# A change to a kernel

A Trainium2 kernel in Tile. Each change is traced through the code before it is run; then its result is given, and at the end why.

## The inputs

From the reference program:

~~~python
D_MODEL = 2048
BATCH = 1
SEQ = 256
DEPTH = 2
GRID_W = 64
CTX_LEN = 256
EPS = 1e-6
NA_HEADS = 8
NA_HEAD_DIM = 128
WIN_R = 8
WIN_C = 16
MLA_HEADS = 8
MLA_Q_RANK = 512
MLA_KV_RANK = 512
MLA_NOPE_DIM = 128
MLA_ROPE_DIM = 64
MLA_V_DIM = 128
MLA_SCALE = (MLA_NOPE_DIM + MLA_ROPE_DIM) ** -0.5
Q_BLOCK = 128
ROPE_BASE = 10000.0
DN_QK_HEADS = 16
DN_V_HEADS = 32
DN_K_DIM = 128
DN_V_DIM = 128
CONV_K = 5
CHUNK = 64
NA_WIDTH = NA_HEADS * NA_HEAD_DIM
MLA_WIDTH = MLA_HEADS * MLA_V_DIM
AB_MIX_WIDTH = NA_WIDTH + MLA_WIDTH
AB_SPLITS = (NA_WIDTH, NA_WIDTH, NA_WIDTH, MLA_Q_RANK, MLA_KV_RANK, MLA_ROPE_DIM, AB_MIX_WIDTH)
AB_IN_WIDTH = sum(AB_SPLITS)
DN_QK_WIDTH = DN_QK_HEADS * DN_K_DIM
DN_MIX_WIDTH = DN_V_HEADS * DN_V_DIM
DN_CONV_WIDTH = 2 * DN_QK_WIDTH + DN_MIX_WIDTH
DN_SPLITS = (DN_CONV_WIDTH, DN_MIX_WIDTH, 2 * DN_V_HEADS, 2 * DN_V_HEADS)
DN_IN_WIDTH = sum(DN_SPLITS)
F32 = jnp.float32
kernel_name = 'hybrid_na_mla_gdn_prefix_trunk'
def setup_inputs(seed: int = 0) -> dict:
    key = jax.random.key(seed)
    ks = iter(jax.random.split(key, 32))
    nrm = lambda shape, scale: jax.random.normal(next(ks), shape, F32) * scale
    ne, no = (DEPTH + 1) // 2, DEPTH // 2
    d = D_MODEL
    dt = jnp.exp(jax.random.uniform(next(ks), (no, 2, DN_V_HEADS), F32, minval=float(np.log(1e-3)), maxval=float(np.log(1e-1))))
    return {
        'x': nrm((BATCH, SEQ, d), 1.0),
        'c': nrm((BATCH, d), 1.0),
        'ctx': nrm((BATCH, CTX_LEN, d), 1.0),
        'c_ctx': nrm((d,), 1.0),
        'ab_w_mod': nrm((ne, d, 3 * d), d ** -0.5),
        'ab_b_mod': nrm((ne, 3 * d), 0.02),
        'ab_norm': 1.0 + nrm((ne, d), 0.1),
        'ab_w_in': nrm((ne, d, AB_IN_WIDTH), d ** -0.5),
        'ab_rpb': nrm((ne, NA_HEADS, 2 * WIN_R - 1, 2 * WIN_C - 1), 0.5),
        'ab_q_norm': 1.0 + nrm((ne, MLA_Q_RANK), 0.1),
        'ab_w_qb': nrm((ne, MLA_Q_RANK, MLA_HEADS * (MLA_NOPE_DIM + MLA_ROPE_DIM)), MLA_Q_RANK ** -0.5),
        'ab_kv_norm': 1.0 + nrm((ne, MLA_KV_RANK), 0.1),
        'ab_w_kvb': nrm((ne, MLA_KV_RANK, MLA_HEADS * (MLA_NOPE_DIM + MLA_V_DIM)), MLA_KV_RANK ** -0.5),
        'ab_w_out': nrm((ne, AB_MIX_WIDTH, d), AB_MIX_WIDTH ** -0.5),
        'dn_w_mod': nrm((no, d, 3 * d), d ** -0.5),
        'dn_b_mod': nrm((no, 3 * d), 0.02),
        'dn_norm': 1.0 + nrm((no, d), 0.1),
        'dn_w_in': nrm((no, d, DN_IN_WIDTH), d ** -0.5),
        'dn_conv': nrm((no, CONV_K, DN_CONV_WIDTH), CONV_K ** -0.5),
        'dn_a_log': jnp.log(jax.random.uniform(next(ks), (no, 2, DN_V_HEADS), F32, minval=1.0, maxval=16.0)),
        'dn_dt_bias': dt + jnp.log(-jnp.expm1(-dt)),
        'dn_o_norm': 1.0 + nrm((no, DN_V_DIM), 0.1),
        'dn_w_out': nrm((no, DN_MIX_WIDTH, d), DN_MIX_WIDTH ** -0.5),
        'final_norm': 1.0 + nrm((d,), 0.1),
    }
def setup_inputs(seed=0):
    import zlib
    import numpy as np
    out = dict(_drawn_inputs(seed))
    spreads = {}
    factors = {'ab_b_mod': 3.918,
     'ab_q_norm': 8.0,
     'ab_kv_norm': 4.017,
     'ab_rpb': 3.858,
     'dn_b_mod': 4.105}
    for name, (base, spread) in spreads.items():
        noise = np.random.default_rng([zlib.crc32(name.encode()), seed]).standard_normal(out[name].shape)
        drawn = base * np.exp(spread * noise) if base else spread * noise
        out[name] = __import__('jax').numpy.asarray(drawn.astype(out[name].dtype))
    for name, factor in factors.items():
        out[name] = (out[name] * factor).astype(out[name].dtype)
    return out
~~~

## The kernel

This version passes the check below. Parts that the changes do not touch are left out, as marked.

~~~python
import math
from contextlib import ExitStack, nullcontext
import concourse.bass as bass
import concourse.tile as tile
from concourse import mybir
from concourse._compat import with_exitstack
F32 = mybir.dt.float32
F32R = mybir.dt.float32r
AF = mybir.ActivationFunctionType
ALU = mybir.AluOpType
AX = mybir.AxisListType
PSUM = bass.MemoryType.PSUM
# ... lines 13 to 15 left out
T = 512
EPS = 1e-6
NA_SCALE = 128 ** -0.5
MLA_SCALE = 192 ** -0.5
NEG = -1.0e30
@with_exitstack
def trunk_kernel(ctx: ExitStack, tc: tile.TileContext, g):
    nc = tc.nc
    V, A, PE, P = nc.vector, nc.scalar, nc.tensor, nc.gpsimd
    const = ctx.enter_context(tc.tile_pool(name="const", bufs=1))
    wp = ctx.enter_context(tc.tile_pool(name="wp", bufs=2))
# ... lines 27 to 31 left out
    def scratch(name, shape):
        return dram.tile(shape, F32, name=name, tag=name)
    def cst(name, shape, src=None):
# ... lines 35 to 39 left out
    ident = cst("ident", [128, 128], g["ident"])
    ones = cst("ones", [128, 128])
# ... lines 42 to 55 left out
    def load_raw(src, n=1024):
# ... lines 57 to 59 left out
    def split(raw, m=1024):
        hi = wp.tile([128, 1024], F32R, name="whi", tag="whi", bufs=3)
        lo = wp.tile([128, 1024], F32R, name="wlo", tag="wlo", bufs=3)
# ... lines 63 to 65 left out
    def load_split(src, n=2048):
        return [split(load_raw(src[:, c:min(n, c + 1024)], min(1024, n - c)), min(1024, n - c))
                for c in range(0, n, 1024)]
    def dense(ps, w, off, kt, xh, xl, k0=0, sl=slice(0, T), first=True, last=True):
# ... lines 70 to 77 left out
    def dense2(ps, w, off, kt, x, k0=0, first=True, last=True):
# ... lines 79 to 98 left out
    def adaln(l, ps, pm, tp, order, bufs=3, after=None):
        wm, bmod, gain = ((g["ab_wm"], ab_bmod, ab_gain), (g["dn_wm"], dn_bmod, dn_gain))[l]
        for f0, n in order:
            ch, m = f0 // 4, 128 * n
            pmod = ps.tile([128, 512], F32, name="pmod", tag=pm[0], bufs=1)
            for kg in range(4):
                src = wm[ch, kg].rearrange("p (q c) -> p q c", q=4)[:, :, f0 % 4 * 128:f0 % 4 * 128 + m]
# ... lines 106 to 129 left out
            if 16 <= f0 < 32:
                f = slice(f0 - 16, f0 - 16 + n)
                V.tensor_scalar(Am[l][:, f, :], md, 1.0, None, op0=ALU.add)
                V.tensor_tensor(Am[l][:, f, :], Am[l][:, f, :], gain[:, f].unsqueeze(2).broadcast_to([128, n, 2]),
                                op=ALU.mult)
            yield
    def adaln_lanes(l, ps, pm, tp, chunks, after=None):
        wm, bmod, gain = ((g["ab_wm"], ab_bmod, ab_gain), (g["dn_wm"], dn_bmod, dn_gain))[l]
        for ch in chunks:
            acc = tp.tile([128, 2, 512], F32, name="lacc", tag="lacc", bufs=1)
            for kg in range(4):
                for i in range(2):
                    raw = tp.tile([128, 2, 512], F32, name="mraw", tag="mraw", bufs=3)
                    with tc.issue_after(after) if after else nullcontext():
                        nc.sync.dma_start(raw, wm[ch, kg].rearrange("p (q c) -> p q c", q=4)[:, 2 * i:2 * i + 2])
                    for q in range(2):
                        k = 4 * kg + 2 * i + q
                        for s in range(2):
                            if k == 0:
                                V.tensor_scalar(acc[:, s], raw[:, q], cond[:, k, s:s + 1], None, op0=ALU.mult)
                            else:
                                V.scalar_tensor_tensor(acc[:, s], raw[:, q], cond[:, k, s:s + 1], acc[:, s],
                                                       op0=ALU.mult, op1=ALU.add)
# ... lines 153 to 155 left out
            for j in range(4):
                for s in range(2):
                    PE.matmul(pt[:, j, s:s + 1], acc[:, s, j * 128:j * 128 + 128], ones[:, 0:1], start=True, stop=True)
            f = slice(4 * ch, 4 * ch + 4)
            md = mods[l][:, f]
            V.tensor_tensor(md, pt, bmod[:, f].unsqueeze(2).broadcast_to([128, 4, 2]), op=ALU.add)
            if 4 <= ch < 8:
                f = slice(4 * ch - 16, 4 * ch - 12)
                V.tensor_scalar(Am[l][:, f], md, 1.0, None, op0=ALU.add)
                V.tensor_tensor(Am[l][:, f], Am[l][:, f], gain[:, f].unsqueeze(2).broadcast_to([128, 4, 2]), op=ALU.mult)
# ... lines 166 to 170 left out
    def rstd_bcast(squares, nb, dim, ps, tag, tp, sq_tag="sq"):
        ss = ps.tile([128, 4], F32, name="ss", tag=tag, bufs=1)
        for tb in range(nb):
            for i, t in enumerate(squares[tb]):
                PE.matmul(ss[:, tb:tb + 1], t, ones[:, 0:1], start=i == 0, stop=i == len(squares[tb]) - 1)
        ms = tp.tile([128, 4], F32, name="ms", tag="ms")
        V.tensor_scalar(ms[:, :nb], ss[:, :nb], 1.0 / dim, EPS, op0=ALU.mult, op1=ALU.add)
        rs = tp.tile([128, 4], F32, name="rs", tag="rs")
        P.tensor_tensor(rs[:, :nb], ms[:, :nb], half[:, :nb], op=ALU.pow)
        dg = tp.tile([128, 4, 128], F32, name="dg", tag=sq_tag)
        rb = ps.tile([128, 512], F32, name="rb", tag=tag, bufs=1)
        for tb in range(nb):
            V.tensor_scalar(dg[:, tb], ident, rs[:, tb:tb + 1], None, op0=ALU.mult)
            PE.matmul(rb[:, tb * 128:(tb + 1) * 128], ones, dg[:, tb], start=True, stop=True)
# ... lines 185 to 187 left out
    def add_squares(acc, srcs, first, tp, n=T, sq_tag="sq", last=False):
# ... lines 189 to 195 left out
    def modulate(l, src, rb, hh, hl, tp, ks=range(KT)):
        for k in ks:
            h = tp.tile([128, T], F32, name="mh", tag="mh", bufs=3)
            for s in range(2):
                sl = slice(s * S, (s + 1) * S)
                shift = mods[l][:, k, s:s + 1]
                V.scalar_tensor_tensor(h[:, sl], src(k, s), Am[l][:, k, s:s + 1], rb[:, sl], op0=ALU.mult, op1=ALU.mult)
                A.activation(hh[:, k, sl], h[:, sl], AF.Identity, bias=shift)
                if k % 3 == 2:
                    V.scalar_tensor_tensor(hl[:, k, sl], h[:, sl], shift, hh[:, k, sl].bitcast(F32),
                                           op0=ALU.add, op1=ALU.subtract)
                else:
                    A.activation(h[:, sl], h[:, sl], AF.Identity, bias=shift)
            if k % 3 != 2:
                P.tensor_tensor(hl[:, k], h, hh[:, k].bitcast(F32), op=ALU.subtract)
# ... lines 211 to 214 left out
    x1d = scratch("x1d", [128, KT, S])
# ... lines 216 to 222 left out
    with tc.tile_pool(name="s0", bufs=2) as tp, tc.tile_pool(name="s0p", bufs=1, space=PSUM) as ps:
# ... lines 224 to 226 left out
        for j in range(0, KT, 4):
            for x, src in xs:
                nc.sync.dma_start(x[:, j:j + 4], src[:, j:j + 4])
        xq = tp.tile([128, 6, 4, S], F32, name="xq", tag="zs", bufs=1)
        sums = [xq[:, 0], xq[:, 1]]
        for j in range(0, KT, 4):
            for i, (x, _) in enumerate(xs):
                sq = xq[:, i if j == 0 else 2 + (j // 2 + i) % 4]
                A.activation(sq, x[:, j:j + 4], AF.Square)
                if j > 0:
                    V.tensor_tensor(sums[i], sums[i], sq, op=ALU.add)
        for t in sums:
            V.tensor_tensor(t[:, 0:2], t[:, 0:2], t[:, 2:4], op=ALU.add)
            V.tensor_tensor(t[:, 0], t[:, 0], t[:, 1], op=ALU.add)
        rb = rstd_bcast([b for t in sums for b in blocks_of(t[:, 0], n=S)], 4, D, ps, "pz3", tp)
# ... lines 242 to 255 left out
        for j, (k0, n) in enumerate(GROUPS):
            ahead = mods_of(j + 1) if j < end else iter(())
            for i in range(0, NS, 2):
# ... lines 259 to 262 left out
                for e in range(2):
                    if not own and j == 0:
                        A.copy(zs[:, i + e - NP], p[e])
# ... lines 266 to 275 left out
    with tc.tile_pool(name="ab", bufs=2, reuse_waits="tile") as tp, \
            tc.tile_pool(name="abp", bufs=2, space=PSUM, reuse_waits="tile") as ps:
        u, last_mm = NS, None
        mr = tc.alloc_tile_pool(name="mr", bufs=2)
        def later(pool, parts, after=None):
            for l, chunks, lanes in parts:
                if lanes:
                    yield from adaln_lanes(l, ps, "pm", pool, chunks, after)
                else:
                    yield from adaln(l, ps, ("pm", "pm"), pool, [(4 * ch, 4) for ch in chunks], after=after)
        ahead, pace = later(mr, ((0, range(8, 12), 1), (1, (0, 1), 1))), 1
        def unit(xh, xl, src=None):
            nonlocal u, last_mm
            if src is None:
                src = wab[u]
                u += 1
            p = mm_tile()
            for c in range(0, 2048, 1024):
                last_mm = dense(p, load_split(src[:, c:c + 1024], 1024), 0, 8, xh, xl, k0=c // 128, first=c == 0, last=c > 0)
# ... lines 295 to 300 left out
        def parts(src, name, n=T, scale=1.0, pool=None, bufs=1):
            t = (pool or tp).tile([128, 2, n], F32R, name=name, tag=name, bufs=bufs)
            both(t[:, 0], t[:, 1], src, scale)
            return t
        def both(hi, lo, src, scale=1.0):
            if scale == 1.0:
                A.copy(hi, src)
                V.tensor_tensor(lo, src, hi.bitcast(F32), op=ALU.subtract)
            else:
                A.mul(hi, src, scale)
                V.scalar_tensor_tensor(lo, src, scale, hi.bitcast(F32), op0=ALU.mult, op1=ALU.subtract)
        def product(ps, a, b, first, last):
            for i, (x, y) in enumerate(((0, 0), (0, 1), (1, 0))):
                PE.matmul(ps, a(x), b(y), start=first and i == 0, stop=last and i == 2)
        def attend(qT, kT, vT, h, bias=None, rope=None):
            pv = ps.tile([128, 4, 128], F32, name="pv", tag="tr", bufs=TR)
            for b in range(4):
                PE.transpose(pv[:, b], vT[:, b * 128:(b + 1) * 128], ident)
            vt = parts(pv.rearrange("p b d -> p (b d)"), "vt")
            po = ps.tile([128, T], F32, name="po", tag="st", bufs=1)
            for s in range(2):
                nk = 4 if s == 0 else 2
                c0 = 0 if s == 0 else S
                N = nk * 128
                PT = tp.tile([128, 2, 4, S], F32R, name="PT", tag="PT", bufs=1)
                for qb in range(2):
                    q0 = s * S + qb * 128
                    sp = ps.tile([128, T], F32, name="sp", tag="sp")
                    product(sp[:, :N], lambda i: qT[:, i, q0:q0 + 128], lambda i: kT[:, i, c0:T], True, rope is None)
                    if rope is not None:
                        qr, kr = rope
                        product(sp[:, :N], lambda i: qr[i][:, q0:q0 + 128], lambda i: kr[i][:, c0:T], False, True)
                    if s == 0 and bias is not None:
                        V.tensor_tensor(sp[:, :S], sp[:, :S], bias[:, qb], op=ALU.add)
                    mx = tp.tile([128, 1], F32, name="mx", tag="mx")
                    V.tensor_reduce(mx, sp[:, :N], axis=AX.X, op=ALU.max, negate=True)
                    pr = tp.tile([128, T], F32, name="pr", tag="pr")
                    sm = tp.tile([128, 1], F32, name="sm", tag="sm")
                    A.activation(pr[:, :N], sp[:, :N], AF.Exp, bias=mx, accum_out=sm)
                    rc = tp.tile([128, 1], F32, name="rc", tag="rc")
                    V.reciprocal(rc, sm)
                    V.tensor_scalar(pr[:, :N], pr[:, :N], rc, None, op0=ALU.mult)
                    pt = ps.tile([128, 4, 128], F32, name="pt", tag="tr", bufs=TR)
                    for b in range(nk):
                        PE.transpose(pt[:, b], pr[:, b * 128:(b + 1) * 128], ident)
                    qs = slice(qb * 128, (qb + 1) * 128)
                    both(PT[:, 0, :nk, qs], PT[:, 1, :nk, qs], pt[:, :nk])
                for b in range(nk):
                    c = (b if s == 0 else 2 + b) * 128
                    product(po[:, s * S:(s + 1) * S], lambda i: vt[:, i, c:c + 128], lambda i: PT[:, i, b],
                            b == 0, b == nk - 1)
                V.tensor_tensor(go[s][:, h], po[:, s * S:(s + 1) * S], go[s][:, h], op=ALU.mult)
        def keep(p, name):
            t = tp.tile([128, T], F32, name=name, tag=name, bufs=1)
            A.copy(t, p)
            return t
        def na_head(h):
            bias = tp.tile([128, 2, S], F32, name="bias", tag="bias")
            nc.sync.dma_start(bias, g["rpb"][h])
            qT = parts(unit(hh, hl), "qT", scale=NA_SCALE)
# ... lines 361 to 363 left out
        for h in range(7):
            attend(*na_head(h))
# ... lines 366 to 372 left out
        for i in range(2):
            qacc = rbl2[:, i]
            for j in range(4 * i, 4 * i + 4):
                A.copy(craw[:, j], unit(hh, hl))
                sq = add_squares(qacc, (craw[:, j],), j == 4 * i, tp, last=j == 4 * i + 3)
            rb = rstd_bcast(blocks_of(qacc, sq), 4, 512, ps, "pm", tp)
            V.tensor_copy(qacc, rb)
            rbl.append(qacc)
        krp = unit(hh, hl)
# ... lines 382 to 388 stand in the diff
            else:
                A.mul(out, p, scale)
            pp = ps.tile([128, S], F32, name="pp", tag="tr", bufs=TR)
            PE.matmul(pp, perm, out[:, :S], start=True, stop=True)
            t = tp.tile([128, S], F32, name="rtmp", tag="mtmp")
# ... lines 394 to 402 stand in the diff
        for i, gain in enumerate((q_gain, kv_gain)):
            for k in range(4):
                j = 4 * i + k
                V.scalar_tensor_tensor(craw[:, j], craw[:, j], gain[:, k:k + 1], rbl[i], op0=ALU.mult, op1=ALU.mult)
                A.copy(ch[:, j], craw[:, j])
                V.tensor_tensor(ch[:, 8 + j], craw[:, j], ch[:, j].bitcast(F32), op=ALU.subtract)
# ... lines 409 to 420 stand in the diff
            for j, (k0, name, sc) in enumerate(((0, "qT", MLA_SCALE), (4, "kT", 1.0), (4, "vT", 1.0))):
# ... lines 422 to 430 stand in the diff
        gx = parts_tile("gx")
        gh, gl = gx[:, 0], gx[:, 1]
        for k in range(KT):
            for s in range(2):
                sl = slice(s * S, (s + 1) * S)
                A.copy(gh[:, k, sl], go[s][:, k])
                V.tensor_tensor(gl[:, k, sl], go[s][:, k], gh[:, k, sl].bitcast(F32), op=ALU.subtract)
        x1 = [abx.tile([128, KT, S], F32, name="x1A", tag="xA"), abx.tile([128, KT, S], F32, name="x1B", tag="xB")]
        qacc = tp.tile([128, T], F32, name="qacc", tag="rope", bufs=1)
        for j in range(KT):
# ... lines 441 to 446 left out
            for s in range(2):
                sl = slice(s * S, (s + 1) * S)
                V.scalar_tensor_tensor(x1[s][:, j], p[:, sl], mods[0][:, 32 + j, s:s + 1], xr[:, sl],
                                       op0=ALU.mult, op1=ALU.add)
# ... lines 451 to 458 left out
        modulate(1, lambda k, s: x1[s][:, k], rb, hh, hl, tp)
        steps(ahead)
        mr.release()
    abx.release()
    dnp = ctx.enter_context(tc.tile_pool(name="dnp", bufs=1, reuse_waits="tile"))
    def dcst(name, shape, src=None):
        t = dnp.tile(shape, F32, name=name, tag=name)
# ... lines 466 to 473 stand in the diff
    egm = dcst("egm", [128, 2, 128])
    eglb = dcst("eglb", [128, 2, 2, 128])
    DW = g["dn_w"]
    U_BA, U_K, U_Q, U_Z, U_V = 0, 1, 17, 33, 65
    spk = [scratch(f"spk{i}", [128, 768]) for i in range(16)]
    spt = [scratch(f"spt{i}", [128, 1024]) for i in range(16)]
# ... lines 480 to 485 stand in the diff
        n = sl.stop - sl.start
        dense(p[:, :n], w, 0, KT, hh, hl, sl=sl)
        return p[:, :n]
    turn = {}
    def alt(name, shape):
        turn[name] = 1 - turn.get(name, 1)
        return vp.tile(shape, F32, name=name, tag=f"{name}{turn[name]}", bufs=1)
    def conv_begin(p, ch, out, x):
        x = x[:, :p.shape[-1]]
        A.copy(x, p)
        A.activation(out, p, AF.Copy, scale=taps[:, ch, 2:3])
        return x
    def conv_taps(x, ch, out, which):
        p3 = x.rearrange("p (s t) -> p s t", t=S)
        o3 = out.rearrange("p (s t) -> p s t", t=S)
        for t in which:
            d = t - 2
            i0, i1 = max(0, -d), S - max(0, d)
            V.scalar_tensor_tensor(o3[:, :, i0:i1], p3[:, :, i0 + d:i1 + d], taps[:, ch, t:t + 1], o3[:, :, i0:i1],
                                   op0=ALU.mult, op1=ALU.add)
    def pair(t):
        return slice(0, 4, 3) if t == 0 else slice(1, 3)
    def tile_act(dst, src, func, halves):
        for st in range(dst.shape[-1] // 128):
            d, c = dst[:, st * 128:(st + 1) * 128], src[:, st // 2 * S:st // 2 * S + S]
# ... lines 511 to 516 left out
    def by_pair(dst, src):
        A.copy(dst.rearrange("p s (h b i) -> p s b h i", h=2, b=2), src.rearrange("p s (b h i) -> p s b h i", b=2, h=2))
    def by_chunk(dst, src):
        for b in range(2):
            for h in range(2):
                nc.sync.dma_start(dst[64 * h + 32 * b:64 * h + 32 * b + 32], src[quad(b, h)])
    def quad(b, h):
        q = 2 * b + h
        return slice(32 * q, 32 * q + 32)
    FULL, XS = slice(0, T), slice(0, S)
    vp = ctx.enter_context(tc.tile_pool(name="vp", bufs=2, reuse_waits="tile"))
    def conv_silu(u, sl, ch, halves):
        return conv_of(dunit(u, sl), ch, halves)
    def conv_of(p, ch, halves):
        n = p.shape[-1]
        acc = vp.tile([128, T], F32, name="acc", tag="acc")[:, :n]
        conv_taps(conv_begin(p, ch, acc, alt("cin", [128, T])), ch, acc, (1, 3, 0, 4))
# ... lines 534 to 537 left out
    def project(u, p):
        for i in range(p.shape[-1] // 128):
            x = x_of[u].rearrange("p (c i) -> p c i", c=4)[:, pair(i % 2)]
            V.scalar_tensor_tensor(x, p[:, i * 128:i * 128 + 128].rearrange("p (h i) -> p h i", h=2),
                                   mods[1][:, 32 + u, 0:1], x, op0=ALU.mult, op1=ALU.add)
    with tc.tile_pool(name="dn", bufs=2, reuse_waits="tile") as tp, \
            tc.tile_pool(name="dnps", bufs=2, space=PSUM, reuse_waits="tile") as ps:
        gst = tp.tile([128, 2, 16, 4, 2], F32, name="gst", tag="QKm", bufs=1)
        km = tp.tile([128, 1024], F32, name="km", tag="kq0", bufs=1)
        bst = km[:, 0:256].rearrange("p (u a k s h) -> p u a k s h", u=8, a=2, k=2, s=4)
# ... lines 548 to 557 stand in the diff
        t2 = tp.tile([128, T], F32, name="t2", tag="rhs")
        nea = tp.tile([128, 1], F32, name="nea", tag="nea", bufs=1)
        hi = slice(64, 128)
        A.activation(bg[:64], p[:64], AF.Sigmoid)
        A.activation(t1[hi], p[hi], AF.Identity, bias=ad[hi, 1:2])
        A.activation(t2[hi], t1[hi], AF.Abs)
        A.activation(t2[hi], t2[hi], AF.Exp, scale=-1.0)
        A.activation(t2[hi], t2[hi], AF.Ln, bias=1.0)
        V.scalar_tensor_tensor(t1[hi], t1[hi], 0.0, t2[hi], op0=ALU.max, op1=ALU.add)
        A.activation(nea[hi], ad[hi, 0:1], AF.Exp)
        V.tensor_scalar(bg[hi], t1[hi], nea[hi], -1.0, op0=ALU.mult, op1=ALU.mult)
        pb = ps.tile([128, 4, 128], F32, name="pb", tag="ks")
        bgp = alt("ac2", [128, T])
        tile_act(bgp, bg, AF.Copy, True)
        for st in range(4):
            PE.transpose(pb[:, st], bgp[:, st * 128:(st + 1) * 128], ident)
        for d in range(2):
            V.tensor_copy(gst[:, d], pb[:, :, 64 + 32 * d:96 + 32 * d].rearrange("p s (k h) -> p k s h", h=2))
            bs = pb[:, :, 32 * d:32 * d + 32].rearrange("p s (u k h) -> p k u s h", k=2, h=2)
# ... lines 577 to 585 stand in the diff
                PE.matmul(pg[:, i], l, gfl[:, d], start=True, stop=True)
            for h in range(2):
                a = (d + h) % 2
                r = slice(64 * h, 64 * h + 64)
                A.activation(neg[r, a], pg[r, 0], AF.Exp)
                A.activation(egm[r, a], pg[r, 1], AF.Exp)
                A.activation(eglb[:, a, h], pg[:, 2 + h], AF.Exp)
        V.tensor_scalar(neg, neg, -1.0, None, op0=ALU.mult)
        NTs = {}
        def head(kh):
            sg, k2 = kh // 2, kh % 2
            nrm = tp.tile([128, 4], F32, name="nrm", tag="nrm")
# ... lines 598 to 603 stand in the diff
                PE.transpose(pt[:, st], ack[:, st * 128:(st + 1) * 128], ident)
            junk = tp.tile([128, 128], F32, name="junk", tag="qtok", bufs=1)
            for st in range(4):
                A.activation(junk, pt[:, st], AF.Square, accum_out=nrm[:, st:st + 1])
            acq = conv_of(pq, kh, False)
            sq = km[:, 512:768].rearrange("p (s t) -> p s t", s=2)
            A.activation(sq.rearrange("p s t -> p (s t)"), acq, AF.Square)
            yield
            ss = ps.tile([128, 2], F32, name="qss", tag="tr", bufs=1)
            for st in range(2):
                PE.matmul(ss[:, st:st + 1], sq[:, st], ones[:, 0:1], start=True, stop=True)
            V.tensor_scalar(qeps[:, kh], ss, 128 * EPS, 128 * EPS * EPS, op0=ALU.mult, op1=ALU.add)
            sp = tp.tile([128, 1792], F32, name="sp", tag="sp", bufs=1)
            kq = sp[:, 0:768].rearrange("p (s t) -> p s t", s=6)
            ktok = sp[:, 768:1280].rearrange("p (s t) -> p s t", s=4)
            AT = sp[:, 1280:1792].rearrange("p (a t h i) -> p a t h i", a=2, t=2, h=2)
            ak = ack.rearrange("p (s t) -> p s t", s=4)
            by_pair(kq[:, 0:2], ak[:, 0:2])
            by_pair(kq[:, 4:6], ak[:, 2:4])
            A.copy(kq[:, 2:4], acq.rearrange("p (s t) -> p s t", s=2))
            A.copy(ktok, pt)
            P.tensor_tensor(nrm, nrm, epsv, op=ALU.add)
# ... lines 626 to 641 stand in the diff
            kk = ps.tile([128, 4, 128], F32, name="kk", tag="kk", bufs=1)
            for st in range(4):
                kt = st if st < 2 else st + 2
                for b in range(2):
                    for h in range(2):
                        r, c, m = quad(b, h), slice(64 * h + 32 * b, 64 * h + 32 * b + 32), slice(64 * h, 64 * h + 64)
# ... lines 648 to 661 stand in the diff
            by_chunk(spt[kh], sp[:, 768:1792])
        def inverse(sg):
            NTu = NTs[sg].rearrange("p a k s h i -> p (a k s h) i")
            U = tp.tile([128, 2, 32, 64], F32, name="U", tag="U", bufs=1)
            X = tp.tile([128, 32, 32], F32, name="X", tag="X", bufs=1)
            L = tp.tile([128, 32, 32], F32, name="L", tag="L", bufs=1)
            P.memset(U[64:128, 0, 0:16, 0:32], 0.0)
            P.memset(U[0:64, 1, 16:32, 32:64], 0.0)
            for b in range(2):
                r = slice(64 * b, 64 * b + 64)
# ... lines 672 to 674 left out
            V.tensor_tensor(bt, bst[:, sg].rearrange("p a k s h -> p a (k s) h"),
                            kinv[:, 2 * sg:2 * sg + 2].rearrange("p k s -> p (k s)").unsqueeze(1).unsqueeze(3)
                            .broadcast_to([128, 2, 8, 2]), op=ALU.mult)
            bv = tp.tile([128, 32], F32, name="bv", tag="bv", bufs=1)
            V.transpose(bv, bt.rearrange("p a c h -> p (a c h)"))
            P.memset(X, 0.0)
            P.memset(X.rearrange("p i j -> p (i j)")[:, 0:1024:33], 1.0)
            for k in range(31):
                rows, cols = slice(k + 1, 32), slice(0, k + 1)
                n, m = 31 - k, k + 1
                o = tp.tile([128, 16 * 16], F32, name="outer", tag="outer")[:, :n * m].rearrange("p (n m) -> p n m", n=n)
                V.scalar_tensor_tensor(o, L[:, rows, k:k + 1].broadcast_to([128, n, m]), bv[:, k:k + 1],
                                       X[:, k:k + 1, cols].broadcast_to([128, n, m]), op0=ALU.mult, op1=ALU.mult)
                V.tensor_tensor(X[:, rows, cols], X[:, rows, cols], o, op=ALU.subtract)
                yield
            (V if sg == 7 else P).tensor_tensor(X, X, bv.unsqueeze(2).broadcast_to([128, 32, 32]), op=ALU.mult)
            for b in range(2):
                r, c = slice(64 * b, 64 * b + 64), slice(32 * b, 32 * b + 32)
                V.transpose(U[r, 0, :, c].rearrange("p u i -> p i u"), X[r])
                yield
                V.transpose(U[r, 1, :, c].rearrange("p u j -> p j u"), X[r].rearrange("p i j -> p j i"))
                yield
            lo, hi = slice(0, 32), slice(32, 64)
            def left(d):
                px = ps.tile([128, 16, 32], F32, name="px", tag="xu")
                for u in range(16):
                    for h in range(2):
                        r1, r2 = quad(0, h), quad(1, h)
                        PE.matmul(px[r2, u], NTu[r1, 16 * d + u, hi], U[r1, 1, 16 * d + u, lo], start=True, stop=True,
# ... lines 704 to 711 left out
            pu = [ps.tile([128, 16, 32], F32, name="pu", tag="xu") for _ in range(2)]
            for u in range(16):
                for d in range(2):
                    for h in range(2):
                        r2 = quad(1, h)
                        out = quad(0, h) if d == 0 else r2
                        ab = Xs[d][r2, u], U[r2, 0, 16 * d + u, hi]
                        PE.matmul(pu[d][out, u], ab[d], ab[1 - d], start=True, stop=True,
                                  tile_position=(r2.start, out.start))
            for d in range(2):
                out, off = (slice(0, 64), hi) if d == 0 else (slice(64, 128), lo)
                A.copy(U[out, d, 16 * d:16 * d + 16, off], pu[d][out])
# ... lines 724 to 761 left out
        def v_store(kh, j, pv):
            for st, t in enumerate(v_of[kh]):
                for i in range(2):
                    A.activation(t[:, i, j], pv[:, 2 * st + i], AF.Copy, scale=vnorm[:, kh, 2 * st + i:2 * st + i + 1])
        def values(kh):
            v_tiles(kh)
            for j in range(2):
                ac2 = conv_silu(U_V + 2 * kh + j, FULL, 32 + 2 * kh + j, False)
                pv = ps.tile([128, 4, 128], F32, name="pvv", tag="tr", bufs=1)
                for st in range(4):
                    PE.transpose(pv[:, st], ac2[:, st * 128:(st + 1) * 128], ident)
# ... lines 773 to 810 left out
        for n, tag, size in (("b", "NT0", 2048), ("c", "NT1", 2048), ("e", "U", 4096), ("f", "sp", 1792), ("g", "kq0", 1024),
# ... lines 812 to 815 left out
        for t in ubc + ubx + ab:
            P.memset(t, 0.0)
        zb = [ubx, ubc, ab]
        kq = [pair_of((("g", 0), ("g", 1)), [4, 128]),
              [tp.tile([128, 2, 128], F32, name="kq1", tag=t, bufs=1) for t in ("QKm", "qtok")]]
# ... lines 821 to 830 left out
        ksp = tp.tile([128, 2, 2, 2, 128], F32R, name="ksp", tag="X", bufs=1)
        vns = pair_of((("f", 6), ("h", 0)), [2, 128])
        def blocks(dst, src):
            nc.sync.dma_start(dst[0:64, :, :, 0:64], src[0:64])
            for a in range(2):
                nc.sync.dma_start(dst[64:128, a, :, 64:128], src[64:128, 1 - a])
# ... lines 837 to 851 left out
        def split_keys(o):
            h, l = ksp[:, o.s, 0], ksp[:, o.s, 1]
            A.copy(h, o.kt)
            P.tensor_tensor(l, o.kt, h.bitcast(F32), op=ALU.subtract)
        def step(o, n):
# ... lines 857 to 864 left out
            pks = ps.tile([128, 4, 128], F32, name="pks", tag=("xu", "kk")[s], bufs=2 - s)
            if not first:
                for i in range(2 - s):
                    for h in range(2):
                        r = slice(64 * h, 64 * h + 64)
                        PE.matmul(pks[r, 2 * i:2 * i + 2], o.kq[:, 2 * i + t, r], St[:, (h + a) % 2],
                                  start=True, stop=True, tile_position=(0, r.start))
                R = Rs[s]
                for e in range(2):
                    V.scalar_tensor_tensor(R[:, e], pks[:, e], neg[:, a, u0 + e:u0 + e + 1], o.v[:, t, e],
                                           op0=ALU.mult, op1=ALU.add)
            if s == 0 and n < 2:
                for e in range(2):
                    A.activation(o.ot[:, t, e], pks[:, 2 + e], AF.Copy, scale=neg[:, a, u0 + e:u0 + e + 1])
            yield
            ptr = ps.tile([128, 4, 128], F32, name="ptr", tag="ks")
            for e in range(2):
                PE.matmul(ptr[:, e], o.ub[:, a, t * 2 + e], R[:, e], start=True, stop=True)
            if not last:
                vs = vss[s]
                for e in range(2):
                    A.activation(vs[0][:, e], ptr[:, e], AF.Copy, scale=egm[:, a, u0 + e:u0 + e + 1])
            if s == 0:
                vn = vns[n % 2]
                A.copy(vn, ptr[:, 0:2])
            if not last:
                for e in range(2):
                    V.scalar_tensor_tensor(vs[1][:, e], ptr[:, e], egm[:, a, u0 + e:u0 + e + 1],
                                           vs[0][:, e].bitcast(F32), op0=ALU.mult, op1=ALU.subtract)
            yield
            if not last:
                p0 = pks[:, 2:4] if s == 1 else ps.tile([128, 2, 128], F32, name="psu", tag="xu")
                psu = [p0, ptr[:, 2:4]]
                for i, (x, y) in enumerate(((0, 0), (0, 1), (1, 0))):
                    for h in range(2):
                        r = slice(64 * h, 64 * h + 64)
                        PE.matmul(psu[h].rearrange("p h v -> p (h v)"), ksp[r, s, x, t],
                                  vs[y][r].rearrange("p h v -> p (h v)"), start=i == 0, stop=i == 2,
                                  tile_position=(64 * h, 0))
                for h in range(2):
                    d = (h + a) % 2
                    if first:
                        A.copy(St[:, d], psu[h])
                    else:
                        for e in range(2):
                            V.scalar_tensor_tensor(St[:, d, e], St[:, d, e], eglb[:, a, h, u0 + e:u0 + e + 1],
                                                   psu[h][:, e], op0=ALU.mult, op1=ALU.add)
# ... lines 912 to 954 left out
        def hi():
            j = len(wt)
            if j < len(W):
# ... lines 958 to 960 left out
                A.copy(h, raws[j])
                wt.append([h])
        def lo():
            j = len(wt) - 1
            if len(wt[j]) == 1:
                h = wt[j][0]
                w = wp.tile([128, 1024], F32R, name="wlo", tag="wlo", bufs=3)
                V.tensor_tensor(w, raws[j], h.bitcast(F32), op=ALU.subtract)
# ... lines 969 to 982 left out
        def value_unit(q):
            o = Unit()
            o.kh, o.j = 1 + q // 2, q % 2
            o.ch = 32 + 2 * o.kh + o.j
# ... lines 987 to 997 left out
        def gate(k, n, go=None):
# ... lines 999 to 1001 left out
            A.copy(gh[:, k:k + n], go)
            P.tensor_tensor(gl[:, k:k + n], go, gh[:, k:k + n].bitcast(F32), op=ALU.subtract)
# ... lines 1004 to 1026 left out
        order = tc.manual_schedule(engines={mybir.EngineType.PE, mybir.EngineType.DVE, mybir.EngineType.Activation})
        order.__enter__()
        hi(), lo()
# ... lines 1030 to 1034 left out
        for st in range(-2, 64 + LAG):
# ... lines 1036 to 1051 left out
            X = step(xs[j], m) if j >= 0 else nothing()
# ... lines 1053 to 1062 left out
            if prev is not None and st % 2 == 0:
                acc = vp.tile([128, T], F32, name="acc", tag="acc")
                x = conv_begin(prev.p, prev.ch, acc, vp.tile([128, T], F32, name="cin", tag="cin0", bufs=1))
# ... lines 1066 to 1070 left out
            take(X, 1)
            take(C, 1)
            hi()
            take(dn, cut[0])
            if prev is not None and st % 2 == 0:
                conv_taps(x, prev.ch, acc, (1, 3))
            if not vals:
                lo()
            if m < 2:
                take(fins, 1)
            take(X, 1)
            take(C, 1)
            if prev is not None and st % 2 == 1:
                pv = ps.tile([128, 4, 128], F32, name="pvv", tag="tr", bufs=1)
                for b in range(4):
                    PE.transpose(pv[:, b], ac2[:, b * 128:(b + 1) * 128], ident)
# ... lines 1087 to 1090 left out
            if not vals:
                hi()
            take(dn, cut[1])
            lo()
            take(X, 1)
            take(C, 1)
            take(dn, cut[2])
            take(X, 1)
            if x is not None and prev is not None and st % 2 == 0:
                conv_taps(x, prev.ch, acc, (0, 4))
# ... lines 1101 to 1121 left out
        for u in [v for e in range(KT - NE) for v in (e, NE + e)]:
            k0 = 24 if u < NE else 0
            w = load_split(g["dn_wo"][u][:, 128 * k0:], 4096 - 128 * k0)
            p = mm_tile() if i % 2 else ps.tile([128, T], F32, name="mm2", tag="ks")
# ... lines 1126 to 1135 left out
        for u in range(0, KT, 2):
            x = xp_of[u // 2]
            V.tensor_tensor(x, x, rb[:, :S].unsqueeze(1).broadcast_to([128, 2, S]), op=ALU.mult)
            (nc.sync, nc.scalar)[u // 2 % 2].dma_start(g["out"][:, u:u + 2], x)
def _layout(inputs):
    import numpy as np
    f = lambda n: np.ascontiguousarray(np.asarray(inputs[n]))
    r = {}
    def fm(a):
        return np.ascontiguousarray(a.T.reshape(-1, 128, a.shape[0]).transpose(1, 0, 2))
    def units(w, kt=None):
        K, C = w.shape
        return np.ascontiguousarray(w.reshape(K // 128, 128, C // 128, 128).transpose(2, 1, 0, 3)).reshape(C // 128, 128, K)
# ... lines 1149 to 1151 left out
    cond = np.empty((128, KT, 2), np.float32)
# ... lines 1153 to 1155 left out
    r["vecs"] = np.ascontiguousarray(np.concatenate(
        [vec(f("ab_norm")[0]), vec(f("dn_norm")[0]), vec(f("final_norm")), vec(f("ab_q_norm")[0]),
         vec(f("ab_kv_norm")[0]), vec(f("ab_b_mod")[0]), vec(f("dn_b_mod")[0]), vec(f("dn_o_norm")[0])], 1))
    for l, n in (("ab_wm", "ab_w_mod"), ("dn_wm", "dn_w_mod")):
        w = f(n)[0].reshape(4, 4, 128, 12, 512)
        r[l] = np.ascontiguousarray(w.transpose(3, 0, 2, 1, 4)).reshape(12, 4, 128, 2048)
    w = f("ab_w_in")[0]
    o = np.cumsum([0, 1024, 1024, 1024, 512, 512, 64, 2048])
    na = np.arange(3072).reshape(3, 8, 128).transpose(1, 0, 2).reshape(-1)
    kr = np.arange(o[5], o[6])
    cols = np.concatenate([np.arange(o[6], o[7]), na[:2688], np.arange(o[3], o[5]), kr, kr, na[2688:]])
    r["ab_w"] = units(w[:, cols])
    wq = f("ab_w_qb")[0].reshape(512, 8, 192)
    wkv = f("ab_w_kvb")[0].reshape(512, 8, 256)
    r["ab_wqr"] = np.ascontiguousarray(units(wq[:, :, 128:].reshape(512, 512)).transpose(1, 0, 2)).reshape(128, 2048)
    wb = np.concatenate([wq[:, :, :128], wkv], 2).reshape(512, 8 * 384)
    r["ab_wb"] = np.ascontiguousarray(units(wb).reshape(8, 3, 128, 512).transpose(0, 2, 1, 3)).reshape(8, 128, 1536)
    r["ab_wo"] = units(f("ab_w_out")[0])
    t = np.arange(256)
    row, col = t // 64, t % 64
    c0 = np.clip(col - 8, 0, 48)
# ... lines 1177 to 1180 left out
    rpp = np.concatenate([rp.reshape(8, -1), np.full((8, 1), NEG, np.float32)], 1)
    idx = np.where(inside, dr * 31 + np.clip(dc, 0, 30), 15 * 31)
    r["rpb"] = np.ascontiguousarray(rpp[:, idx].reshape(8, 2, 128, 256).transpose(0, 2, 1, 3))
    r["ident"] = np.eye(128, dtype=np.float32)
    p = np.arange(128)
    d = p % 64
    inv = (np.float32(10000.0) ** (-np.arange(16, dtype=np.float32) / np.float32(16))).astype(np.float32)
    pos = np.where((d < 32)[:, None], row[None, :], col[None, :]).astype(np.float32)
    ang = (pos * inv[d % 16][:, None]).astype(np.float32)
    sgn = np.where(d % 32 < 16, -1, 1).astype(np.float32)[:, None]
    perm = np.zeros((128, 128), np.float32)
    perm[p ^ 16, p] = 1
    r["ropet"] = np.concatenate([np.cos(ang).astype(np.float32), np.sin(ang).astype(np.float32) * sgn, perm], 1)
    w = f("dn_w_in")[0]
    cols = np.concatenate([np.arange(12288, 12416), np.arange(2048, 4096), np.arange(0, 2048),
                           np.arange(8192, 12288), np.arange(4096, 8192)])
    r["dn_w"] = units(w[:, cols])
    r["taps"] = np.ascontiguousarray(f("dn_conv")[0].reshape(5, 64, 128).transpose(2, 1, 0))
    ad = np.zeros((128, 2), np.float32)
    ad[64:, 0] = f("dn_a_log")[0].reshape(-1)
    ad[64:, 1] = f("dn_dt_bias")[0].reshape(-1)
    r["ad"] = ad
    r["dn_wo"] = units(f("dn_w_out")[0])
    p, j = np.arange(128)[:, None], np.arange(128)[None, :]
    h = lambda n: n % 64 // 32
    t = lambda n: n // 64 * 32 + n % 32
    hj, tj = j // 64, j % 64
    c = np.arange(64)[None, :]
# ... lines 1209 to 1217 stand in the diff
    import concourse.tile as _tile
    nc = _bacc.Bacc("TRN2", target_bir_lowering=False, num_devices=1)
    g = {n: nc.dram_tensor(n, a.shape, F32, kind="ExternalInput").ap() for n, a in arrays.items()}
    g["out"] = nc.dram_tensor("out", (128, KT, S), F32, kind="ExternalOutput").ap()
    with _tile.TileContext(nc, schedule_with_timeline_sim=True) as tc:
        trunk_kernel(tc, g)
    return nc
def kernel(**inputs):
    import numpy as np
# ... lines 1227 to 1230 left out
    o = np.asarray(r.results[0]["out"])
    return np.ascontiguousarray(o.transpose(2, 1, 0)).reshape(1, S, D)
~~~

## The check

Each version is built for the chip and then run in the instruction-level simulator with its race detector on. The run must end, and the outputs must be finite and agree with the reference within bounds. A version can fail by a data race, a semaphore race, a deadlock, NaN or inf, wrong values, a read of memory that it has not written, or a refusal by the build. The simulator fills memory that was never written with NaN and refuses most reads of bytes that still belong to an earlier tile. Tile gives a tile its slot at its first write; tiles of one tag take their slots in the order in which the code first writes them, while other ready work may be reordered; a deadlock over slots is found when the kernel is built. The race detector takes semaphore waits and drains, with what follows from them, as order. Queue order serves between TensorE's matmuls and transposes, except in the row-tile case below; on another engine it does not order a compute instruction's write after an earlier compute instruction's read, whatever the distance. It also counts as data races, when nothing orders them, two engines on one PSUM bank and 32-partition quadrant, reads included; two matmuls from different row tiles of one tiling mode into one bank and quadrant; and two Pool instructions in which different Q7 cores both read or both write the same 16 partitions, the cores being counted from each operand's start partition. A wait on an engine's compute instruction covers its earlier compute instructions. Most reads of SBUF or PSUM bytes last written under another tensor's name are refused, padding included.

## Change 1, to the kernel above

~~~diff
--- before.py
+++ after.py
@@ -382,7 +382,7 @@
         rt = tp.tile([128, 2 * S + 128], F32, name="ropet", tag="ropet", bufs=1)
         nc.scalar.dma_start(rt, g["ropet"])
         cosT, sinT, perm = rt[:, :S], rt[:, S:2 * S], rt[:, 2 * S:]
-        def roped(p, hi, lo, scale):
+        def roped(p, scale, parts_of):
             out = tp.tile([128, T], F32, name="rope", tag="rope", bufs=1)
             if scale == 1.0:
                 A.copy(out, p)
@@ -394,9 +394,10 @@
             V.tensor_tensor(t, pp, sinT, op=ALU.mult)
             V.tensor_tensor(out[:, :S], out[:, :S], cosT, op=ALU.mult)
             V.tensor_tensor(out[:, :S], out[:, :S], t, op=ALU.add)
-            both(hi, lo, out)
+            for r, hi, lo in parts_of:
+                both(hi, lo, out[r])
         kr = tp.tile([128, 2, T], F32R, name="kr", tag="kr", bufs=1)
-        roped(krp, kr[:, 0], kr[:, 1], 1.0)
+        roped(krp, 1.0, [(slice(0, 128), kr[:, 0], kr[:, 1])])
         na7 = na_head(7)
         cx = parts_tile("cx")
         ch, qr = cx[:, 0], cx[:, 1]
@@ -409,12 +410,16 @@
         cr.release()
         mr = tc.alloc_tile_pool(name="mr2", bufs=2, reuse_waits="tile")
         ahead = later(mr, ((1, (2, 3, 8), 0),))
+        rows = slice(0, 64), slice(64, 128)
         attend(*na7)
         w = load_split(g["ab_wqr"])
         for j in range(4):
             p = mm_tile()
             dense(p, w, j * 512, 4, ch, ch[:, 8:])
-            roped(p, qr[:, j], qr[:, 4 + j], MLA_SCALE)
+            for e in range(2):
+                A.activation(qr[rows[1 - e], 4 * j + 2 * e:4 * j + 2 * e + 2],
+                             ones[rows[1 - e], 0:1].unsqueeze(2).broadcast_to([64, 2, T]), AF.Copy, scale=0.0)
+            roped(p, MLA_SCALE, [(rows[e], *[qr[rows[e], 4 * j + 2 * e + i] for i in range(2)]) for e in range(2)])
         for h in range(8):
             w = load_split(g["ab_wb"][h], 1536)
             o = []
@@ -422,9 +427,8 @@
                 p = mm_tile()
                 last_mm = dense(p, w, j * 512, 4, ch, ch[:, 8:], k0)
                 o.append(keep(p, name) if name == "vT" else parts(p, name, scale=sc))
-            r = slice(64 * (h % 2), 64 * (h % 2) + 64)
             steps(ahead, 1)
-            attend(*o, 8 + h, None, ([qr[r, 4 * i + h // 2] for i in range(2)], [kr[r, i] for i in range(2)]))
+            attend(*o, 8 + h, None, ([qr[:, 2 * h + i] for i in range(2)], [kr[:, i] for i in range(2)]))
         steps(ahead)
         steps(later(mr, ((1, (9,), 0),), last_mm))
         pace = 0
@@ -466,8 +470,8 @@
         if src is not None:
             nc.sync.dma_start(t, src)
         return t
-    incl = dcst("incl", [128, 3, 64], g["dnc"][:, 1152:1344].rearrange("p (a n) -> p a n", a=3))
-    seg = dnp.tile([128, 3, 128], F32R, name="seg", tag="seg")
+    side = dnp.tile([128, 3, 64], F32R, name="side", tag="side")
+    idr = dnp.tile([128, 128], F32R, name="idr", tag="idr")
     taps = dcst("taps", [128, 64, 5], g["taps"])
     ad = dcst("ad", [128, 2], g["ad"])
     neg = dcst("neg", [128, 2, 128])
@@ -480,6 +484,7 @@
     spu = [scratch(f"spu{i}", [128, 2, 16, 64]) for i in range(8)]
     spz = [scratch(f"spz{i}", [128, 2, S]) for i in range(16)]
     god = scratch("god", [128, 28, S])
+    sums = [scratch(f"sums{d}", [128, 256]) for d in range(2)]
     def dunit(u, sl):
         w = load_split(DW[u])
         p = mm_tile()
@@ -548,10 +553,12 @@
         kinv, knorm = [km[:, c:c + 64].rearrange("p (k s) -> p k s", s=4) for c in (256, 320)]
         vnorm = tp.tile([128, 16, 4], F32, name="vnorm", tag="vnorm", bufs=1)
         qeps = tp.tile([128, 16, 2], F32, name="qeps", tag="qeps", bufs=1)
-        ch = tp.tile([128, 1792], F32, name="cumh", tag="sp", bufs=1)[:, :1152].rearrange("p (a n) -> p a n", a=9)
-        nc.sync.dma_start(ch, g["dnc"][:, 0:1152].rearrange("p (a n) -> p a n", a=9))
+        cons = tp.tile([128, 1792], F32, name="cons", tag="sp", bufs=1)[:, :1600]
+        nc.sync.dma_start(cons, g["dnc"])
+        ch = cons[:, 0:768].rearrange("p (a n) -> p a n", a=6)
         cum, rest, hones = ch[:, 0:2], ch[:, 2:4], ch[:, 4:6]
-        A.copy(seg, ch[:, 6:9])
+        A.copy(side, cons[:, 768:960].rearrange("p (a n) -> p a n", a=3))
+        A.copy(idr, ident)
         p = dunit(U_BA, FULL)
         bg = vp.tile([128, T], F32, name="bg", tag="acc")
         t1 = vp.tile([128, T], F32, name="t1", tag="acc")
@@ -577,9 +584,28 @@
             for k in range(2):
                 V.tensor_copy(bst[:, :, d, k], bs[:, k])
         gfl = gst.rearrange("p a k s h -> p a (k s h)")
-        ghl = [tp.tile([128, 2, 128], F32R, name=f"ghl{i}", tag=f"ghl{i}", bufs=1) for i in range(2)]
-        A.copy(ghl[0], gfl)
-        V.tensor_tensor(ghl[1], gfl, ghl[0].bitcast(F32), op=ALU.subtract)
+        pgt = ps.tile([128, 2, 128], F32, name="pgt", tag="ks")
+        for d in range(2):
+            PE.matmul(pgt[:, d], gfl[:, d], cum[:, d], start=True, stop=True)
+        gts = tp.tile([128, 2, 2, 128], F32R, name="gts", tag="X", bufs=1)
+        gcol = [tp.tile([128, 8, 64], F32R, name=f"gcol{d}", tag="rhs") for d in range(2)]
+        grow = [tp.tile([128, 2, 128], F32R, name=f"grow{d}", tag=f"ghl{d}", bufs=1) for d in range(2)]
+        for d in range(2):
+            g_in = pgt[:, d].rearrange("p (b h i) -> p b h i", b=2, h=2)
+            g_hl = [gts[:, d, x].rearrange("p (h b i) -> p b h i", b=2, h=2) for x in range(2)]
+            A.copy(g_hl[0], g_in)
+            V.tensor_tensor(g_hl[1], g_in, g_hl[0].bitcast(F32), op=ALU.subtract)
+            nc.sync.dma_start(sums[d], gts[:, d].bitcast(F32).rearrange("p x n -> p (x n)"))
+            A.copy(gcol[d].rearrange("p u i -> p (u i)"), cons[:, 960:1472])
+            for e in range(2):
+                A.copy(grow[d][:, e], cons[:, 1472:1600])
+        def load_sums(kh):
+            for d in range(2):
+                src = sums[d][8 * kh:8 * kh + 8]
+                for h in range(2):
+                    nc.sync.dma_start(grow[d][32:48, kh % 2].bitcast(F32).rearrange("r (b h i) -> r h b i", b=2, h=2)[:, h],
+                                      src.rearrange("u (x h b i) -> (u x) h b i", x=2, h=2, b=2)[:, h])
+                nc.sync.dma_start(gcol[d][0:4].bitcast(F32), src.rearrange("u (r i) -> r u i", r=4))
         for d in range(2):
             pg = ps.tile([128, 4, 128], F32, name="pg", tag="ks")
             for i, l in enumerate((cum[:, d], rest[:, d], hones[:, 0], hones[:, 1])):
@@ -598,6 +624,7 @@
             DTs = []
             ack = conv_silu(U_K + kh, FULL, 16 + kh, True)
             yield
+            load_sums(kh)
             pq = dunit(U_Q + kh, XS)
             pt = ps.tile([128, 4, 128], F32, name="ptk", tag="ks")
             for st in range(4):
@@ -626,16 +653,12 @@
             P.tensor_tensor(knorm[:, kh], nrm, root, op=ALU.pow)
             V.reciprocal(kinv[:, kh], nrm)
             for d, c, n in ((0, 0, 4), (1, 2, 4), (1, 1, 2)):
-                pd = ps.tile([128, 512], F32, name="pd", tag="xu")[:, :128 * n]
-                for i in range(2):
-                    rhs = tp.tile([128, 8, 64], F32R, name="rhs", tag="rhs")[:, :2 * n]
-                    sh = [128, 2 * n, 64]
-                    P.tensor_tensor(rhs, ghl[i].bitcast(F32)[:, d, kh * 8:kh * 8 + 2 * n].unsqueeze(2).broadcast_to(sh),
-                                    incl[:, c].unsqueeze(1).broadcast_to(sh), op=ALU.mult)
-                    PE.matmul(pd, seg[:, c], rhs.rearrange("p u i -> p (u i)"), start=i == 0, stop=i == 1)
+                pd = ps.tile([128, 512], F32, name="pd", tag="xu")[:, :128 * n].rearrange("p (u i) -> p u i", i=64)
+                PE.matmul(pd, idr, side[:, c].unsqueeze(1).broadcast_to([128, 2 * n, 64]), start=True, stop=False)
+                PE.matmul(pd, grow[d][:, kh % 2], gcol[d][:, :2 * n], start=False, stop=True)
                 DTs.append(tp.tile([128, n, 2, 64], F32, name="DT", tag="DT") if n == 4 else
                            tp.tile([128, n, 2, 64], F32, name="DTo", tag="DTo", bufs=1))
-                A.activation(DTs[-1].rearrange("p s h i -> p (s h i)"), pd, AF.Exp)
+                A.activation(DTs[-1].rearrange("p s h i -> p (s h) i"), pd, AF.Exp, scale=-1.0 if c == 2 else 1.0)
             yield
             if k2 == 0:
                 NTs[sg] = tp.tile([128, 2, 2, 4, 2, 64], F32, name="NT", tag=f"NT{sg % 3}", bufs=1)
@@ -648,14 +671,10 @@
                         mv = kq[:, kt:kt + 3:2, m] if st < 2 else kq[:, kt:kt + 1, m]
                         PE.matmul(kk[r, st, 0:128 if st < 2 else 64], kq[:, kt, c], mv, start=True, stop=True,
                                   tile_position=(0, r.start))
-            QKm = tp.tile([128, 2, 2, 64], F32, name="QKm", tag="QKm", bufs=1)
-            for d in range(2):
-                V.tensor_tensor(QKm[:, d], kk[:, 0:2, 64:128], incl[:, d].unsqueeze(1).broadcast_to([128, 2, 64]),
-                                op=ALU.mult)
             for d in range(2):
                 V.tensor_tensor(NTs[sg][:, d, k2], DTs[d], kk[:, :, 0:64].unsqueeze(2).broadcast_to([128, 4, 2, 64]),
                                 op=ALU.mult)
-                V.tensor_tensor(AT[:, d], DTs[2 * d][:, 0:2], QKm[:, d].unsqueeze(2).broadcast_to([128, 2, 2, 64]),
+                V.tensor_tensor(AT[:, d], DTs[2 * d][:, 0:2], kk[:, 0:2, 64:128].unsqueeze(2).broadcast_to([128, 2, 2, 64]),
                                 op=ALU.mult)
                 yield
             nc.sync.dma_start(spk[kh], sp[:, 0:768])
@@ -1209,9 +1228,12 @@
     cum = [(h(p) == hj) & m for m in (t(p) <= tj, t(p) >= tj)]
     rest = [(h(p) == hj) & m for m in (t(p) > tj, t(p) < tj)]
     hon = [np.broadcast_to(h(p) == e, (128, 128)) for e in range(2)]
-    seg = [(h(p) == h(j)) & m for m in (t(p) > t(j), t(p) < t(j), t(p) >= t(j))]
-    inc = [t(p) <= c, t(p) >= c, t(p) < c]
-    r["dnc"] = np.concatenate([m.astype(np.float32) for m in cum + rest + hon + seg + inc], 1)
+    far = np.float32(1e30)
+    side = [np.where(t(p) > c, -far, 0), np.where(t(p) < c, -far, 0), np.where(t(p) > c, far, 0)]
+    u = np.arange(512)[None, :] // 64
+    cols = np.where((p >= 32) & (p < 48) & ((p - 32) // 2 == u), -1, 0)
+    rows = (p < 4) & (j // 64 == p % 2)
+    r["dnc"] = np.concatenate([m.astype(np.float32) for m in cum + rest + hon + side + [cols, rows]], 1)
     return r
 def _program(arrays):
     import concourse.bacc as _bacc
~~~

### Trace

1. The diff in order.
   - `roped` takes a list of (rows, hi, lo). `kr` uses one entry with all 128 rows.
   - `qr` is indexed `4*j+2*e+i` instead of `j` and `4+j`. An ACT write zeroes the opposite 64 rows, and `attend` contracts 128 rows.
   - `incl` and `seg` go. `side` [128,3,64] and `idr` [128,128], both F32R, come in pool `dnp`.
   - DRAM scratch `sums0` and `sums1` [128,256] are added.
   - `cons` (tag `sp`, 1600 columns) holds cum, rest, hon, side, cols and rows.
   - `pgt` (PSUM tag `ks`), `gts` (tag `X`), two `gcol` (tag `rhs`) and two `grow` (tags `ghl0`, `ghl1`) replace `ghl`. `load_sums(kh)` fills parts of `grow` and `gcol` by DMA.
   - `pd` becomes an identity matmul plus one matmul of `grow` and `gcol`. The Exp gets a scale of -1 for c == 2. `QKm` goes.
   - `_layout` packs `dnc` anew.

2. The `qr` indices: j=0,e=0 gives 0,1; j=1,e=1 gives 6,7; j=3,e=1 gives 14,15. `ch[:, 8 + j]` reaches 15 for the first half of the same `cx` tile, and the second half is shaped alike. Head h = 2j+e reads `2*h+i`, the same numbers. Is every row written? Rows `rows[e]` come from `both`, and rows `rows[1 - e]` from the Copy with scale 0.0 of `ones`, [64,1] to [64,1,1] broadcast to [64,2,T]. Both happen before `attend`. The two halves of `kr` hold the same key, because `cols` has `kr, kr`, so the zero rows add 0 times finite values. In `both` the operands start on partition 0 or 64 together. This closes.

3. Widths of `dnc`: 6·128 = 768, plus 3·64 = 960, plus 512 = 1472, plus 128 = 1600. The slices `0:768`, `768:960`, `960:1472` and `1472:1600` match. The slot `sp` is 1792 wide. The later `sp` tile is first written in `head`, after all printed readers of `cons`. Pool `dnp` goes from 768+1536 bytes to 768+512, so it shrinks.

4. Slots and PSUM. `t2` and the two `gcol` share `rhs` with the pool's two buffers. `t2` is last read in the `t1` combination, so the third tile can take its slot. `gts` is last read by the DMAs to `sums`, before `X` in `inverse`. `pb`, `pgt`, `pg` rotate through the two `ks` buffers, each with readers issued already. `pgt` receives two complete matmuls with start and stop on disjoint columns, and nothing accumulates there. `pd` opens with start=True from `idr`, then accumulates with start=False over the same columns: one group, one bank (512 fp32). No bits are lost.

5. Memory of `gcol` and `grow`: whole tiles are first written by A.copy, so rows outside 0:4 and 32:48 are defined. DMAs then replace rows 0:4 of `gcol` and 32:48 of `grow`. Cross-queue ordering of DMA, copy and matmul, also through the DRAM tiles, is Tile's dependency tracking. Every new VectorE operation has only one PSUM input (`g_in`, or `kk` with `DTs` in SBUF). This closes.

6. Mask sense without `QKm`: for d=0 `side[:,0]` is -1e30 where t(p) > c, so Exp gives 0 exactly where the old `incl[:,0]` was 0. For d=1 the AT product uses `DTs[2]` (c=1), with -1e30 where t(p) < c, matching `incl[:,1]`. For c=2, +1e30 with scale -1 gives 0. The identity matmul adds 0·1e30 = 0, still finite. The masks hold.

7. Column order of `pgt`. `PE.matmul(pgt[:, d], gfl[:, d], cum[:, d])` yields row m = (k s h) and column j of `cum`. `cum` is `(h(p) == hj) & (t(p) <= tj)` with `hj, tj = j // 64, j % 64`. So column j is chunk j//64 at time j%64: order (h b i). Only the partitions p have order (b h i), by `h(n) = n % 64 // 32`.

8. What does the copy do with that? `g_in = pgt[:, d].rearrange("p (b h i) -> p b h i")` reads the columns as (b h i), and `g_hl` writes them to "(h b i)". Position 64 of `pgt` (chunk 1, time 0) is named b=1,h=0 and lands at position 32 of `gts`. Position 32 (chunk 0, time 32) lands at 64. So `gts` ends in order (b h i), by true names.

9. Do the readers expect that order? `gcol[d][0:4]` takes "u (r i) -> r u i" with r=4: row r holds 64 consecutive positions as 64 times. It now holds (h, i32) of one b. `grow` rows 32:48 take "(x h b i)" and place it at "(b h i)", which assumes input order (h b i). `rows = (p < 4) & (j // 64 == p % 2)` selects by j//64, while output partition j is (b h i): `kk` writes `quad(b, h)` from columns `64 * h + 32 * b`, and `side` uses t(p). There j//64 is b. Could the swaps cancel?

10. By hand, d=0, j=0 (chunk 0, time 0), column i=32. The old sum took times 1..32 of chunk 0. The new first term is `gts` position 32 = cumulative chunk 1, time 0. The subtracted term is `grow` column 0 = `gts` position 0 = cumulative chunk 0, time 0. The result is g1[0] - g0[0], not C0[32] - C0[0]. They do not cancel. In general the first term is C(chunk i//32, time 32·(j//64)+i%32), and the subtracted one C(chunk b(j), time 32·h(j)+j%32).

11. Size of the error. Take j=63: b=0, h=1, t(j)=31. At i=32 the mask is open, since 31 > 32 is false. First term: chunk 1, time 0. Subtracted: chunk 0, time 63. pd = C1[0] - C0[63]. g is negative, so this is plus nearly a whole chunk of decay. The old exponents were never positive.

12. Does that overflow? g = -exp(a_log)·softplus(x + dt_bias), exp(a_log) between 1 and 16, dt from 1e-3 to 1e-1. The projection x has a spread near 1.3, so softplus averages about twice dt. Heads with exp(a_log)·dt above about 0.7 give over 88 across 64 tokens. By the uniform and log-uniform draws that is roughly 6 percent of 64 head-directions, thus a few. fp32 Exp passes its maximum near 88 and gives inf. Lesser heads still give e^20 to e^60, and the 31 steps of `inverse` multiply such entries together in `X`, which overflows too.

13. Inf in `DTs` enters `NTs` and `AT` through `kk`, then matmuls in which inf meets 0 or inf of opposite sign, hence NaN. The Exp writes `neg`, `egm` and `eglb` use `pg` and are untouched.

14. Weighing: no printed line shows a race, slot cycle or refused operand. The column order mix-up is certain on every schedule. Its effect is wrong decay factors with positive exponents, which should reach inf in the Exp or the inverse before a mere comparison could find finite differences. Finite wrong values are the second choice. The forecast is inf or NaN.

Verdict before the run: it produces NaN or inf (chance of passing: 4 in 100).

### Result

The version produced NaN or inf.

~~~text
NonfiniteError: outer_9737 has 31 nonfinite elements, 0.2783764367816092%
~~~

## Trying a fix

Steps 8 to 10 found it; step 12 foresaw the product overflow. The 31 elements at 0.27838 percent give 11136 = 128·29·3, so `outer_9737` belongs to `k` = 2 in `inverse`. The repair keeps `gts` in (h b i) and makes `rows` select by `h(j)`.

~~~diff
--- before.py
+++ after.py
@@ -592,6 +592,6 @@
         grow = [tp.tile([128, 2, 128], F32R, name=f"grow{d}", tag=f"ghl{d}", bufs=1) for d in range(2)]
         for d in range(2):
-            g_in = pgt[:, d].rearrange("p (b h i) -> p b h i", b=2, h=2)
-            g_hl = [gts[:, d, x].rearrange("p (h b i) -> p b h i", b=2, h=2) for x in range(2)]
+            g_in = pgt[:, d]
+            g_hl = [gts[:, d, x] for x in range(2)]
             A.copy(g_hl[0], g_in)
             V.tensor_tensor(g_hl[1], g_in, g_hl[0].bitcast(F32), op=ALU.subtract)
@@ -1233,5 +1233,5 @@
     u = np.arange(512)[None, :] // 64
     cols = np.where((p >= 32) & (p < 48) & ((p - 32) // 2 == u), -1, 0)
-    rows = (p < 4) & (j // 64 == p % 2)
+    rows = (p < 4) & (h(j) == p % 2)
     r["dnc"] = np.concatenate([m.astype(np.float32) for m in cum + rest + hon + side + [cols, rows]], 1)
     return r
~~~

Rows 0:4 of `gcol` become whole chunks in time order, `rows` picks the chunk of output partition j, and `grow` subtracts that chunk's sum at t(j). Open exponents are then never positive, as before the change. No slot, instruction or DMA is added. The remaining risks are a clash in the left-out head schedule over the single `gcol` per direction, and rounding where two cumulative sums cancel; both look small. Chance of passing: 85 in 100.

The patched version passed the check.

The run confirms that both edits together clear the non-finite values and agree with the reference; neither edit was run alone, and nothing was run on a chip. The patch cures the fault, adds no order and gives up no part of the change. The cause's "belongs to `k` = 2" is too narrow: `k` = 28 gives n = 3 and m = 29, the same product. No printed line shows another place to mend.

## Why change 1 failed

The rule is that both terms of the difference must be sums of the output partition's chunk, the first at the time of the column and the subtracted one at the time of the partition. `cum` fixes the order of `pgt` as (h b i), both loads in `load_sums` assume it, and the output partitions are (b h i). The old `seg` kept to one chunk by its factor `h(p) == h(j)`, and that sum did not use the columns of `cum`. Each edit has its own part: the copy fixes what both loads read, the selector which chunk the first term takes at each output partition. A chip would compute the same wrong exponents; this is arithmetic in the code, not a checker rule.

The trace in hindsight. The forecast was right. Steps 7 to 11 decided it; positions 64 to 32, C1[0] - C0[63] and the selector by b recount correctly. Step 12's "roughly 6 percent" is an estimate that rests on its 0.7, and "spread near 1.3" and "twice dt" are guesses. Step 13 builds on "Inf in `DTs` enters `NTs` and `AT`"; the message does not show that, since it names `outer`. Step 12's other route, growth over the steps of `inverse`, fits. Whether an Exp of a later head also overflows was not run. The widths, masks, `qr` indices, slots and group flags of steps 2 to 6 stand also in the patched version, which supports them. The runs showed no second fault.

To carry over. When a sum of masked terms is replaced by a difference of cumulative sums, write out the column order that the constant matrix gives, follow one off-origin index such as position 32 or 64 through each rearrange and selector, and check that both terms name the chunk of the output element, each at the time that it should have.
